# A change to a kernel

A Trainium2 kernel in raw Bass. Each change is traced through the code before it is run; then its result is given, and at the end why.

## The inputs

From the reference program:

~~~python
D_MODEL = 1024
BATCH = 1
SEQ = 256
DEPTH = 2
HEAD_DIM = 64
MOBA_HEADS = 8
SB_HEADS = 8
MOBA_WIDTH = MOBA_HEADS * HEAD_DIM
SB_WIDTH = SB_HEADS * HEAD_DIM
ATTN_IN = 3 * (MOBA_WIDTH + SB_WIDTH)
ATTN_OUT = MOBA_WIDTH + SB_WIDTH
MOBA_BLOCK = 256
MOBA_TOPK = 3
MOBA_Q_CHUNK = 32
SB_Q_BLOCK = 128
ROPE_THETA = 500000.0
ROPE_DIMS = HEAD_DIM // 4
GDN_HEADS = 8
GDN_HEAD_DIM = 128
GDN_WIDTH = GDN_HEADS * GDN_HEAD_DIM
GDN_IN = 4 * GDN_WIDTH + 2 * GDN_HEADS
GDN_CONV = 4
GDN_CHUNK = 64
FFN_HIDDEN = -(-8 * D_MODEL // (3 * 256)) * 256
N_EVEN = (DEPTH + 1) // 2
N_ODD = DEPTH // 2
EPS = 1e-6
CTX_LEN = 256
GRID_W = 64
D_FF = 2816
N_MOD = 9
D_MIX = 1024
F_GROUPS = 4
F_GROUP_DIM = 64
F_W = F_GROUPS * F_GROUP_DIM
CONV_HEADS = 4
CONV_HEAD_DIM = 64
CONV_W = CONV_HEADS * CONV_HEAD_DIM
CONV_K = 3
MLA_HEADS = 8
QK_NOPE = 64
QK_ROPE = 32
V_DIM = 64
Q_LORA = 384
KV_LORA = 256
MLA_OUT = MLA_HEADS * V_DIM
ROPE_BASE = 10000.0
AXIS_ROPE = QK_ROPE // 2
Q_BLOCK = 128
def setup_inputs(seed=0):
    out = dict(first_inputs(seed))
    for name, value in second_inputs(seed + 1).items():
        if name != "x":
            out[name + "_2"] = value
    return out
def setup_inputs(seed=0):
    import zlib
    import numpy as np
    out = dict(_drawn_inputs(seed))
    spreads = {}
    factors = {'norm_mix_g': 2.749,
     'gdn_norm_g': 4.95,
     'ctx_2': 3.817,
     'ffn1_norm_2': 8.0,
     'mix_norm_2': 5.676,
     'q_norm_2': 38.927,
     'kv_norm_2': 41.057,
     'ffn2_norm_2': 42.153,
     'final_norm_2': 8.129}
    for name, (base, spread) in spreads.items():
        noise = np.random.default_rng([zlib.crc32(name.encode()), seed]).standard_normal(out[name].shape)
        drawn = base * np.exp(spread * noise) if base else spread * noise
        out[name] = jnp.asarray(drawn.astype(out[name].dtype))
    for name, factor in factors.items():
        out[name] = (out[name] * factor).astype(out[name].dtype)
    return out
~~~

## The kernel

This version passes the check below. Parts that the changes do not touch are left out, as marked.

~~~python
from contextlib import ExitStack
import numpy as np
import concourse.bass as bass
from concourse import mybir
F32 = mybir.dt.float32
F32R = mybir.dt.float32r
I32 = mybir.dt.int32
ACT = mybir.ActivationFunctionType
ALU = mybir.AluOpType
AX_X = mybir.AxisListType.X
P = 128
D = 1024
KD = D // P
T = 256
NT = T // P
FFN = 2816
EPS = 1e-6
NEG = -1e30
HEADS = 8
DH = 64
SCALE = DH ** -0.5
GD = 128
MLA_QK = 96
MLA_SCALE = float(MLA_QK) ** -0.5
F_DIM = 64
ROPE_THETA = 500000.0
MOD1, MOD2 = 6, 9
RING = 4
AHEAD = 3
BODY = 4
HALF = 512
ADA_A, ADA_B, NORM_BANK = 4, 5, 7
FFN_PARTS = ((0, 8), (8, 8), (16, 6))
# ... lines 34 to 93 left out
VECTOR_TILES = (
# ... lines 95 to 99 left out
def vector_columns():
    at = {}
    for n, rows in enumerate(VECTOR_TILES):
        col = n * P
        for name, count in rows:
            at[name] = col
            col += count
    return at
class Linear:
    def __init__(self, kind, weight, kt, n, tokens, row0=0, offsets=None, stride=BODY * P, loads=None, ada=None, **more):
        self.kind, self.weight, self.kt, self.n, self.tokens = kind, weight, kt, n, tokens
        self.row0, self.offsets, self.stride, self.loads, self.ada = row0, offsets, stride, loads, ada
        self.bodies = n // BODY
        self.more = more
        if loads is None and offsets is None:
            self.offsets = [k * P for k in range(BODY)]
    def pieces(self, j, b=None):
        if self.loads is not None:
            return self.loads[j]
        if b is None:
            b, j = j // BODY, j % BODY
        return [(0, b * self.stride + self.offsets[j], P)]
    def columns(self, j):
        return P if self.loads is None else max(a + n for a, _, n in self.loads[j])
def plan():
    st = [("setup",), ("modulation", "first", 0, 4)]
    def ffn(w_in, w_out, layer, tokens, norm, hosts):
        for n, (f0, nf) in enumerate(FFN_PARTS):
            cols = [f0 * P, FFN + f0 * P, (f0 + 1) * P, FFN + (f0 + 1) * P]
            st.append(Linear("swiglu", (w_in, layer), KD, 2 * nf, tokens, offsets=cols, stride=2 * P, ada=hosts[2 * n]))
            st.append(Linear("residual", (w_out, layer), nf, KD, tokens, row0=f0 * P, source="a", gate=norm,
                             last=n == len(FFN_PARTS) - 1, first=n == 0, ada=hosts[2 * n + 1]))
# ... lines 132 to 152 left out
    loads = [[(0, a, P)] for a in cols] + [[(32 * r, kr, 32) for r in range(4)]]
    for layer in range(2):
# ... lines 155 to 169 left out
NORMS = {"mix": ("first", "norm_mix_g", 0, 1.0), "ffn": ("first", "norm_ffn_g", 3, 1.0),
         "ffn1": ("second", "ffn1_norm_2", 0, 0.5), "mla": ("second", "mix_norm_2", 3, 1.0),
         "ffn2": ("second", "ffn2_norm_2", 6, 0.5)}
def number(stages):
    g = h_blocks = a_blocks = units = norms = subs = silus = sqs = ssqs = 0
    slot_dmas = [0] * RING
    tiles = []
# ... lines 177 to 233 left out
def build(nc, dram, out, stages):
    tiles = number(stages)
    table, const_at = constants()
    vec_at = vector_columns()
    with ExitStack() as stack:
        def sb(name, shape, dt=F32):
            return stack.enter_context(nc.sbuf_tensor(name, shape, dt))
        def sem(name):
            return stack.enter_context(nc.semaphore(name))
        SLOT = KD * P
# ... lines 244 to 249 left out
        ada_raw = sb("ada_raw", [P, 2, 2, HALF])
# ... lines 251 to 264 left out
        def at(name, kib, shape, dt=F32):
            offset = (base + 63) // 64 * 64 + int(kib * 1024)
            size = int(np.prod(shape[1:])) * 4
            assert offset + size <= limit, (name, offset + size - limit)
            return nc.alloc_sbuf_tensor_at(name, shape, dt, offset=offset)
# ... lines 270 to 321 left out
        ps = stack.enter_context(nc.psum_tensor("ps", [P, 8, 2 * T], F32))
        def const(name, k=None):
            a, n = const_at[name]
            return consts[:, a:a + n] if k is None else consts[:, a + k * T:a + (k + 1) * T]
# ... lines 326 to 340 left out
        s_ada_in = [sem(f"modulation_rows_loaded_{k}") for k in range(2)]
        s_ada_use = sem("modulation_rows_used")
# ... lines 343 to 360 left out
        def event(name):
            if name not in done:
                done[name] = sem(name)
            return done[name]
        count = {}
        def fires(eng, name, ins, n=1):
            ins.then_inc(event(name), n)
            count[name] = count.get(name, 0) + n
            return count[name]
        def w_rows(lin):
            name, layer = lin.weight
            r = dram[name][layer][lin.row0:lin.row0 + lin.kt * P, :]
            return r.rearrange("(k p) n -> p k n", p=P)
        def streams(tokens):
            return range(tokens // T)
        def cols(c):
            return slice(c * T, (c + 1) * T)
        def over_bodies(eng, lin, turns, emit, first=0):
            if turns - first >= 2:
                with eng.Fori(first, turns) as b:
                    emit(b)
            else:
                for b in range(first, turns):
                    emit(b)
        steps = {"act": [act_chain, 0], "dve": [dve_chain, 0], "pool": [pool_chain, 0]}
        def link(eng, ins, who):
            steps[who][1] += 1
            ins.then_inc(steps[who][0], 1)
            eng.wait_ge(*steps[who])
        def spread(a, n):
            return a.unsqueeze(1).to_broadcast([P, n, a.shape[-1]])
        def tiles_before(st):
            i = next(n for n, s in enumerate(stages) if s is st)
            return sum(s.n for s in stages[:i] if isinstance(s, Linear))
        def units_before(st):
            n = 0
            for s in stages:
                if s is st:
                    return n
                if isinstance(s, Linear):
                    n += s.ada[2] if s.ada else 0
                elif s[0] == "modulation":
                    n += s[3]
        def blk(j, n=1):
            return proj[:, j * T:(j + n) * T]
        def rows_of(u):
            r = (u % 2) * DH
            q = u // 2 if u < 8 else 12 + (u - 8) // 2
            return slice(r, r + DH), q, q + 4
# ... lines 410 to 476 left out
            def exps(u):
                act.wait_ge(event("scores_scaled"), u + 1)
                s, p = sc[:, u % 2], pr[:, u % 2]
                if u < 8:
                    nc.scalar.activation(p[:, 0:P], s[:, 0:P], ACT.Exp, bias=stat[:, u, 2:3], accum_out=stat[:, u, 4:5])
                    nc.scalar.activation(p[:, P:3 * P], s[:, P:3 * P], ACT.Exp, bias=stat[:, u, 3:4],
                                         accum_out=stat[:, u, 5:6]).then_inc(event("exps"), 1)
                else:
                    link(act, nc.scalar.activation(p, s, ACT.Abs), "act")
                    link(act, nc.scalar.activation(p, p, ACT.Exp, scale=-1.0), "act")
                    nc.scalar.activation(p, p, ACT.Ln, bias=1.0).then_inc(event("exps"), 1)
            def out_weights(u):
                if u < 8:
                    act.wait_ge(event("middle"), u + 1)
                    nc.scalar.copy(pt[:, u % 2], ps[:, 2 + u % 2, 0:3 * P]).then_inc(event("weights_out"), 1)
                else:
                    act.wait_ge(event("log_weights"), u - 7)
                    nc.scalar.activation(pt[:, u % 2], scn[:, u % 2], ACT.Exp).then_inc(event("weights_out"), 1)
# ... lines 495 to 503 left out
        def attention_vector(dve, st):
            V = nc.vector
# ... lines 506 to 510 left out
            def front(u):
                dve.wait_ge(event("scores"), u + 1)
                if u >= 2:
                    dve.wait_ge(event("probs"), u - 1)
                s, bank = sc[:, u % 2], ps[:, u % 2, 0:3 * P]
                if u < 8:
                    link(dve, V.scalar_tensor_tensor(out=s, in0=bank, scalar=SCALE, in1=const("causal"), op0=ALU.mult, op1=ALU.add), "dve")
                    V.tensor_reduce(stat[:, u, 0:1], s[:, 0:P], AX_X, ALU.max)
                    link(dve, V.tensor_reduce(stat[:, u, 1:2], s[:, P:3 * P], AX_X, ALU.max), "dve")
                    V.tensor_scalar(stat[:, u, 2:4], stat[:, u, 0:2], -1.0, None, ALU.mult).then_inc(event("scores_scaled"), 1)
                else:
                    V.tensor_scalar(s, bank, SCALE, None, ALU.mult).then_inc(event("scores_scaled"), 1)
            def probabilities(u):
                dve.wait_ge(event("exps"), u + 1)
                s, p = sc[:, u % 2], pr[:, u % 2]
                if u < 8:
                    link(dve, V.reciprocal(stat[:, u, 6:8], stat[:, u, 4:6]), "dve")
                    V.tensor_scalar(p[:, 0:P], p[:, 0:P], stat[:, u, 6:7], None, ALU.mult)
                    V.tensor_scalar(p[:, P:3 * P], p[:, P:3 * P], stat[:, u, 7:8], None, ALU.mult).then_inc(event("probs"), 1)
                else:
                    link(dve, V.scalar_tensor_tensor(out=p, in0=s, scalar=0.0, in1=p, op0=ALU.max, op1=ALU.add), "dve")
                    V.tensor_tensor(p, p, const("valid"), ALU.mult).then_inc(event("probs"), 1)
            def log_weights(u):
                dve.wait_ge(event("middle"), u + 1)
                dve.wait_ge(event("sb_masked"), u - 7)
                V.tensor_tensor(scn[:, u % 2], scn[:, u % 2], ps[:, 2 + u % 2, 0:3 * P], ALU.subtract).then_inc(event("log_weights"), 1)
            for i in range(18):
# ... lines 538 to 543 left out
                if i >= 3 and i % 2:
                    b = (i - 3) // 2
                    dve.wait_ge(event("att_hi"), b + 1)
                    V.tensor_tensor(h_lo[:, b, 0:T], ps[:, 4 + b % 2, 0:T], h_hi[:, b, 0:T].bitcast(F32), ALU.subtract).then_inc(s_h, 1)
        def attention_gpsimd(pool, st):
            pool.wait_ge(s_rope, 2)
            for j in range(8):
                pool.wait_ge(event("rotated"), j // 2 + 1)
                nc.gpsimd.tensor_tensor(blk(j), blk(j), rope[:, 0, :], ALU.mult).then_inc(event("rope_cos_part"), 1)
            for u in range(8, 16):
                pool.wait_ge(event("scores_scaled"), u + 1)
                if u >= 10:
                    pool.wait_ge(event("weights_out"), u - 1)
                nc.gpsimd.tensor_tensor(scn[:, u % 2], sc[:, u % 2], const("invalid"), ALU.add).then_inc(event("sb_masked"), 1)
        GROUPS = 4
        def head_t(kind, h, c=None):
            b = blk(8 * kind + h)
            return b if c is None else b[:, c * P:(c + 1) * P]
# ... lines 562 to 578 left out
            def prepare(gr):
                pe.wait_ge(event("gate_rows_in"), gr + 1)
                if gr:
                    pe.wait_ge(event("group_prepared"), gr)
                mm(ps[:, 0, :], ones, d_a[:].rearrange("p m n -> p (m n)"), start=True, stop=True)
                mm(ps[:, 1, :], ones, d_b[:].rearrange("p m n -> p (m n)"), start=True, stop=True)
                for m in range(4):
                    h, c = 2 * gr + m // 2, m % 2
                    mm(ps[:, 2, m * P:(m + 1) * P], head_t(1, h, c), head_t(1, h, c), start=True, stop=True)
                    last = mm(ps[:, 3, m * P:(m + 1) * P], head_t(1, h, c), head_t(0, h, c), start=True, stop=True)
                last.then_inc(event("group_products"), 1)
            def merge(G, level, s):
                n = (G * 7 + level) * 2 + s
                pe.wait_ge(event("merge_masked"), n + 1)
                if level == 0:
                    pe.wait_ge(event("group_prepared"), 2 * G + 2)
                else:
                    pe.wait_ge(event("merged"), n - 1)
                for m in range(4):
                    last = mm(ps[:, s, m * P:(m + 1) * P], inv_m[:, s, m], inv_x[:, s, m], start=True, stop=True)
                last.then_inc(event("merge_bx"), 1)
            def merge2(G, level, s):
                n = (G * 7 + level) * 2 + s
                pe.wait_ge(event("merge_bx_copied"), n + 1)
                for m in range(4):
                    if level < 6:
                        mm(ps[:, 2 + s, m * P:(m + 1) * P], inv_y[:, s, m], inv_t[:, s, m], start=True, stop=True)
                for m in range(4):
                    last = mm(ps[:, 4 + s, m * P:(m + 1) * P], inv_t[:, s, m], inv_y[:, s, m], start=True, stop=True)
                last.then_inc(event("merge_xbx"), 1)
# ... lines 609 to 654 left out
        def delta_silus(st):
            i = next(n for n, s in enumerate(stages) if s is st)
            return stages[i - 1].silu0 + stages[i - 1].n
        def delta_scalar(act, st):
            A = nc.scalar.activation
# ... lines 660 to 696 left out
        def qk_rstd(act, j):
            act.wait_ge(event("qk_sums"), j + 1)
            if j >= 2:
                act.wait_ge(event("qk_normed"), j - 1)
            r = tmp[:, 2 * (j % 2):2 * (j % 2) + 2].rearrange("p a n -> p (a n)")
            link(act, nc.scalar.activation(r, ps[:, 2 + j % 2, :], ACT.Ln, bias=const("eps")), "act")
            nc.scalar.activation(r, r, ACT.Exp, scale=-0.5).then_inc(event("qk_rstd"), 1)
        def delta_vector(dve, st):
            V = nc.vector
# ... lines 706 to 753 left out
            def merged(G, level, s):
                n = (G * 7 + level) * 2 + s
                dve.wait_ge(event("merge_xbx"), n + 1)
                if level < 6:
                    V.tensor_tensor(inv_x[:, s], inv_x[:, s], ps[:, 2 + s, :].rearrange("p (m n) -> p m n", m=4), ALU.subtract)
                V.tensor_tensor(inv_y[:, s], inv_y[:, s], ps[:, 4 + s, :].rearrange("p (m n) -> p m n", m=4), ALU.subtract).then_inc(event("merged"), 1)
# ... lines 760 to 794 left out
            for G in range(2):
# ... lines 796 to 801 left out
                finish(2 * G + 1)
        def delta_gpsimd(pool, st):
            for G in range(2):
                for level in range(7):
                    for s in range(2):
                        n = (G * 7 + level) * 2 + s
                        pool.wait_ge(event("group_prepared"), 2 * G + 2)
                        if level:
                            pool.wait_ge(event("merge_bx"), n - 1)
                        nc.gpsimd.tensor_tensor(inv_m[:, s], inv_l[:, s], spread(const(f"merge{level}"), 4), ALU.mult).then_inc(event("merge_masked"), 1)
        def mixer_base(st):
            return 0 if st[1] == 0 else 1
# ... lines 814 to 835 left out
        def fourier_tokens(pe, st, i):
            mm = nc.tensor.matmul
            b = 4 * mixer_base(st)
            pe.wait_ge(event("fourier_copied"), b + i + 1)
            if i >= 2:
                pe.wait_ge(event("mixed_lo"), b + i - 1)
            m = fm[:, i % 2]
            for t in range(NT):
                mm(ps[:, 2 + i % 2, 0:T], m[:, t, 0:P], const("dft_cos", t), start=(t == 0), stop=False)
                last = mm(ps[:, 2 + i % 2, 0:T], m[:, t, P:T], const("dft_sin", t), start=False, stop=(t == NT - 1))
            last.then_inc(event("fourier_done"), 1)
# ... lines 847 to 850 left out
            def fourier_out(i):
                f, c = i % 2, i // 2
                act.wait_ge(event("fourier_done"), b + i + 1)
                nc.scalar.copy(h_hi[:, f, cols(c)], ps[:, 2 + i % 2, 0:T]).then_inc(event("mixed_hi"), 1)
# ... lines 855 to 874 left out
        def latent_parts(n_s):
            return ([(11 + k, 3 + k, c) for k in range(2) for c in range(2)],
                    [(8 + k, k, c) for k in range(3) for c in range(n_s)])
        def lat_base(st):
            return 0 if mixer_base(st) == 0 else 10
        def mixer_vector(dve, st):
            V = nc.vector
# ... lines 882 to 884 left out
            dve.wait_ge(s_evac, tiles_before(st))
            def squares(i, first, n, tok):
                V.tensor_tensor(sq[:, i, 0:tok], proj2[:, first, 0:tok], proj2[:, first, 0:tok], ALU.mult)
                for k in range(1, n):
                    link(dve, V.tensor_tensor(tmp2[:, 0:tok], proj2[:, first + k, 0:tok], proj2[:, first + k, 0:tok], ALU.mult), "dve")
                    last = V.tensor_tensor(sq[:, i, 0:tok], sq[:, i, 0:tok], tmp2[:, 0:tok], ALU.add)
                    if k < n - 1:
                        link(dve, last, "dve")
                last.then_inc(event("latents_squared"), 1)
# ... lines 894 to 896 left out
            def fourier_lo(i):
                f, c = i % 2, i // 2
                dve.wait_ge(event("mixed_hi"), b + i + 1)
                V.tensor_tensor(h_lo[:, f, cols(c)], ps[:, 2 + i % 2, 0:T], h_hi[:, f, cols(c)].bitcast(F32), ALU.subtract).then_inc(event("mixed_lo"), 1)
# ... lines 901 to 907 left out
                def lo(k):
                    _, dst, c = parts[k]
                    dve.wait_ge(event("latent_hi"), n0 + k + 1)
                    V.tensor_tensor(lat_lo[:, dst, cols(c)], tmp[:, (n0 + k) % 4], lat_hi[:, dst, cols(c)].bitcast(F32), ALU.subtract).then_inc(event("lat_written"), 1)
# ... lines 912 to 938 left out
        def mla_units(st):
            units = [(h, 0, 0, 2 * T) for h in range(HEADS)]
            return units + ([(h, T, T, T) for h in range(HEADS)] if st[1] == 0 else [])
        def mla_base(st):
            return 0 if st[1] == 0 else 16
# ... lines 944 to 960 left out
            def scores(i):
                h, q0, k0, nk = units[i]
                if i >= 2:
                    pe.wait_ge(event("mla_exps"), b0 + i - 1)
                for t in range(NT):
                    last = mm(ps[:, 2 * (i % 2) + t, 0:nk], qh[0:MLA_QK, h, q0 + t * P:q0 + (t + 1) * P], kv[0:MLA_QK, h, k0:k0 + nk],
                              start=True, stop=True)
                last.then_inc(event("mla_scores"), 1)
            def middle(i):
                _, _, _, nk = units[i]
                pe.wait_ge(event("mla_probs"), b0 + i + 1)
                if i >= 1:
                    pe.wait_ge(event("mla_copied_act"), b0 + i)
                    pe.wait_ge(event("mla_copied_dve"), b0 + i)
                for t in range(NT):
                    for k in range(nk // P):
                        last = tr(ps[:, 4 + t, k * P:(k + 1) * P], p2[:, i % 2, t, k * P:(k + 1) * P], ident)
                last.then_inc(event("mla_turned"), 1)
            def values(i):
                h, q0, k0, nk = units[i]
                pe.wait_ge(event("mla_copied_act"), b0 + i + 1)
                pe.wait_ge(event("mla_copied_dve"), b0 + i + 1)
                if i % 2 == 0 and i >= 4:
                    pe.wait_ge(s_h, st[2] + i // 2 - 1)
                r = slice((i % 2) * DH, (i % 2 + 1) * DH)
                for k in range(nk // P):
                    last = mm(ps[r, 6 + (i // 2) % 2, 0:T], v_tok2[:, k0 // P + k, h * DH:(h + 1) * DH], pt2[:, i % 2, k], start=(k == 0), stop=(k == nk // P - 1))
                if i % 2:
                    last.then_inc(event("mla_pair"), 1)
# ... lines 990 to 997 left out
        def mla_scalar(act, st):
# ... lines 999 to 1005 left out
            def exps(i):
                _, _, _, nk = units[i]
                act.wait_ge(event("mla_max"), b0 + i + 1)
                for t in range(NT):
                    last = nc.scalar.activation(p2[:, i % 2, t, 0:nk], ps[:, 2 * (i % 2) + t, 0:nk], ACT.Exp, scale=MLA_SCALE,
                                                bias=stat2[:, i, 2 + t:3 + t], accum_out=stat2[:, i, 4 + t:5 + t])
                last.then_inc(event("mla_exps"), 1)
            for i in range(n + 2):
                if i < n:
                    exps(i)
                if 1 <= i < n + 1:
                    nk = units[i - 1][3]
                    act.wait_ge(event("mla_turned"), b0 + i)
                    nc.scalar.copy(pt2[:, (i - 1) % 2, 0:nk // P, 0:P], ps[:, 4, 0:nk].rearrange("p (k n) -> p k n", n=P)).then_inc(event("mla_copied_act"), 1)
                if i >= 3 and i % 2:
                    b = (i - 3) // 2
                    act.wait_ge(event("mla_pair"), b0 // 2 + b + 1)
                    nc.scalar.copy(h_hi[:, 4 + b % 4, cols(b // 4)], ps[:, 6 + b % 2, 0:T]).then_inc(event("mla_hi"), 1)
        def mla_vector(dve, st):
            V = nc.vector
            units, b0, L = mla_units(st), mla_base(st), mixer_base(st)
            for h in range(HEADS):
# ... lines 1028 to 1032 left out
                V.tensor_tensor(q, q, rot2[r, h % 2], ALU.add).then_inc(event("q_roped"), 1)
            n = len(units)
            def maxima(i):
                _, _, _, nk = units[i]
                dve.wait_ge(event("mla_scores"), b0 + i + 1)
                for t in range(NT):
                    last = V.tensor_reduce(stat2[:, i, t:t + 1], ps[:, 2 * (i % 2) + t, 0:nk], AX_X, ALU.max)
                link(dve, last, "dve")
                V.tensor_scalar(stat2[:, i, 2:4], stat2[:, i, 0:2], -MLA_SCALE, None, ALU.mult).then_inc(event("mla_max"), 1)
            def probabilities(i):
                _, _, _, nk = units[i]
                dve.wait_ge(event("mla_exps"), b0 + i + 1)
                link(dve, V.reciprocal(stat2[:, i, 6:8], stat2[:, i, 4:6]), "dve")
                for t in range(NT):
                    p = p2[:, i % 2, t, 0:nk]
                    last = V.tensor_scalar(p, p, stat2[:, i, 6 + t:7 + t], None, ALU.mult)
                last.then_inc(event("mla_probs"), 1)
            for i in range(n + 2):
                if i < n:
                    maxima(i)
                if 1 <= i < n + 1:
# ... lines 1054 to 1056 left out
                    V.tensor_copy(pt2[:, (i - 1) % 2, 0:nk // P, P:T], ps[:, 5, 0:nk].rearrange("p (k n) -> p k n", n=P)).then_inc(event("mla_copied_dve"), 1)
                if i >= 3 and i % 2:
                    b = (i - 3) // 2
                    dve.wait_ge(event("mla_hi"), b0 // 2 + b + 1)
                    d = (slice(None), 4 + b % 4, cols(b // 4))
                    V.tensor_tensor(h_lo[d], ps[:, 6 + b % 2, 0:T], h_hi[d].bitcast(F32), ALU.subtract).then_inc(s_h, 1)
        def lat_blocks(lin):
            i = next(n for n, s in enumerate(stages) if s is lin)
            total = 0
            for s in stages[:i]:
                if not isinstance(s, Linear) and s[0] == "mixer":
                    total += 4 + 3 * (1 if s[1] else 2)
            return total
        block = stack.enter_context(nc.Block())
        @block.sync
        def _(sp):
            sp.dma_start(consts[:], dram["constants"]).then_inc(s_in, 16)
            sp.dma_start(x_in[:], dram["x"][0].rearrange("(t p) d -> p t d", p=P)).then_inc(s_in, 16)
            sp.dma_start(ctx_in[:], dram["ctx_2"][0].rearrange("(t p) d -> p t d", p=P)).then_inc(s_in, 16)
            sp.dma_start(pos_i[:], dram["positions"].to_broadcast([P, T])).then_inc(s_in, 16)
            sp.dma_start(heads_c[:, 0, :], dram["gdn_a_log"].to_broadcast([P, HEADS])).then_inc(s_in, 16)
            sp.dma_start(heads_c[:, 1, :], dram["gdn_dt_bias"].to_broadcast([P, HEADS])).then_inc(s_in, 16)
            sp.wait_ge(s_zero, 1)
            n = 0
            for t, rows in enumerate(VECTOR_TILES):
                r = 0
                for name, k in rows:
                    src = {"b_mod_2": lambda: dram["b_mod_2"][0:1], "b_mod_2'": lambda: dram["b_mod_2"][1:2]}.get(name, lambda: dram[name])()
                    rank = len(src.shape)
                    letters = "abc"[:rank]
                    flat = src.rearrange(" ".join(letters) + " -> (" + " ".join(letters) + ")") if rank > 1 else src
                    sp.dma_start(vec_in[r:r + k, t, :], flat.rearrange("(r q) -> r q", q=P)).then_inc(s_in, 16)
                    r += k
                    n += 1
            def load(lin, j, b):
                g = lin.g0 + (j if b is None else BODY * b + j)
                first = lin.g0 + j
                slot = first % RING
                if not (isinstance(g, int) and g < RING):
                    sp.wait_ge(s_lo, g - RING + 1)
                rows = w_rows(lin)
                dst = raw[:, slot, 0:lin.kt * P].rearrange("p (k n) -> p k n", k=lin.kt)
                for to, col, n in lin.pieces(j, b):
                    src = rows[:, :, bass.ds(col, n)]
                    sp.dma_start(dst[:, :, to:to + n], src).then_inc(s_raw[slot], 16)
            for st in stages:
                if not isinstance(st, Linear):
                    continue
                if st.loads is None and st.bodies >= 2:
                    peel = 1 if st.g0 == 0 else 0
                    for j in range(peel * BODY):
                        load(st, j, None)
                    over_bodies(sp, st, st.bodies, lambda b: [load(st, k, b) for k in range(BODY)], peel)
                else:
                    for j in range(st.n):
                        load(st, j, None)
            if any(not isinstance(s, Linear) and s[0] == "norm" and s[1] == "final" for s in stages):
                sp.wait_ge(s_outc, 2)
            sp.dma_start(out[0].rearrange("(t p) d -> p t d", p=P), y_out[:]).then_inc(s_out, 16)
            sp.wait_ge(s_out, 16)
        @block.gpsimd
        def _(pool):
            def unit(which, first, n, unit0, b):
                name, per = ("ada_w", 2 * MOD1) if which == "first" else ("w_mod_2", 2 * MOD2)
                layer, u = first // per, first % per
                w = dram[name][layer].rearrange("(k p) n -> p k n", p=P)
                for k in range(4):
                    if k >= 2 or not (isinstance(b, int) and unit0 + b == 0):
                        pool.wait_ge(s_ada_use, KD * (unit0 + b) + 2 * (k - 1))
                    pool.dma_start(ada_raw[:, k % 2], w[:, 2 * k:2 * k + 2, bass.ds((u + b) * HALF, HALF)]).then_inc(s_ada_in[k % 2], 16)
            n_units = 0
            for st in stages:
                if isinstance(st, Linear):
                    if st.ada:
                        which, first, n = st.ada
                        u0 = n_units
                        if n >= 2:
                            with pool.Fori(0, n) as b:
                                unit(which, first, n, u0, b)
                        else:
                            unit(which, first, n, u0, 0)
                        n_units += n
                elif st[0] == "modulation":
                    for b in range(st[3]):
                        unit(st[1], st[2], st[3], n_units, b)
                    n_units += st[3]
                elif st[0] == "attention":
                    attention_gpsimd(pool, st)
                elif st[0] == "delta":
                    delta_gpsimd(pool, st)
        @block.tensor
        def _(pe):
            mm, tr = nc.tensor.matmul, nc.tensor.transpose
            def tile(lin, j, b, h_waits):
                g = lin.g0 + (j if b is None else BODY * b + j)
                slot = (lin.g0 + j) % RING
                m = P if b is not None else lin.columns(j)
                n = lin.tokens
                src = lin.more.get("source", "h")
                s0 = lin.more.get("source0", 0)
                hi, lo = {"h": (h_hi, h_lo), "a": (a_hi, a_lo), "lat": (lat_hi, lat_lo)}[src]
                pe.wait_ge(s_lo, g + 1)
                if not (isinstance(g, int) and g < RING):
                    pe.wait_ge(s_evac, g - RING + 1)
                for k in range(lin.kt):
                    if h_waits is not None:
                        pe.wait_ge(*h_waits(k))
                    for w, v in ((w_hi, hi), (w_lo, hi), (w_hi, lo)):
                        last = mm(ps[0:m, slot, 0:n], w[:, slot, k * P:k * P + m], v[:, s0 + k, 0:n],
                                  start=(k == 0 and w is w_hi and v is hi), stop=(k == lin.kt - 1 and v is lo))
                last.then_inc(s_tile, 1)
            def unit_sums(lin_ada, unit0, b):
                dual = lin_ada[0] == "second"
                pe.wait_ge(s_ada_use, KD * (unit0 + b + 1))
                if not (isinstance(b, int) and unit0 + b == 0):
                    pe.wait_ge(s_mod, unit0 + b)
                for c in range(2 if dual else 1):
                    for q in range(4):
                        last = tr(ps[:, ADA_A + c, q * P:(q + 1) * P], ada_acc[:, c, q * P:(q + 1) * P], ident)
                last.then_inc(s_ada_T, 1)
            def waits(lin):
                src = lin.more.get("source", "h")
                if src == "a":
                    return lambda k: (s_alo, lin.a0 - lin.kt + k + 1)
                if src == "lat":
                    total = lat_blocks(lin)
                    return lambda k: (event("lat_written"), total)
                i = next(n for n, s in enumerate(stages) if s is lin)
                prev = stages[i - 1]
                if not isinstance(prev, Linear) and prev[0] == "norm":
                    per = prev[3] // T
                    return lambda k: (s_h, prev[4]["h"] + per * (k + 1))
                return lambda k: (s_h, lin.h_need)
            def linear(lin):
                w = waits(lin)
                def body(b):
                    for k in range(BODY):
                        tile(lin, k, b, w if k == 0 else None)
                    if lin.ada and lin.ada[2] == lin.bodies:
                        unit_sums(lin.ada, lin.unit0, b)
                if lin.loads is None and lin.bodies >= 2 and not (lin.ada and lin.ada[2] != lin.bodies):
                    peel = 1 if lin.g0 == 0 else 0
                    for j in range(peel * BODY):
                        tile(lin, j, None, w if j == 0 else None)
                    if peel and lin.ada:
                        unit_sums(lin.ada, lin.unit0, 0)
                    over_bodies(pe, lin, lin.bodies, body, peel)
                else:
                    for j in range(lin.n):
                        tile(lin, j, None, w if j == 0 else None)
                        if lin.ada and j % BODY == BODY - 1 and j // BODY < lin.ada[2]:
                            unit_sums(lin.ada, lin.unit0, j // BODY)
            for st in stages:
                if isinstance(st, Linear):
                    linear(st)
                elif st[0] == "setup":
                    pe.wait_ge(s_in, 16 * (6 + sum(len(r) for r in VECTOR_TILES)))
                    for t in range(4):
                        last = tr(ps[:, 0, t * P:(t + 1) * P], vec_in[:, t, :], ident)
# ... lines 1216 to 1223 left out
                    pe.wait_ge(s_vec, 1)
                elif st[0] == "modulation":
                    for b in range(st[3]):
                        unit_sums((st[1],), 0, b)
# ... lines 1228 to 1246 left out
                elif st[0] == "mla":
                    mla_tensor(pe, st)
        def tile_of(g):
            return tiles[g] if g < len(tiles) else None
        def steps_of(eng, lin, epilogue, split, after_body):
            def straight(j):
                epilogue(lin, j, None)
                nxt = tile_of(lin.g0 + j + AHEAD)
                if nxt:
                    split(nxt[0], nxt[1], None)
            loops = lin.bodies - 1 if lin.loads is None and lin.bodies >= 3 else 0
            def body(b):
                for k in range(BODY):
                    epilogue(lin, k, b)
                    split(lin, k + AHEAD, b)
                    after_body(lin, k, b)
# ... lines 1263 to 1271 left out
        def split_index(lin, j, b):
            g = lin.g0 + (j if b is None else BODY * b + j)
            return g, (lin.g0 + j) % RING
        def raw_count(lin, j, b):
            if b is None:
                return 16 * lin.dmas[j]
            return 16 * (lin.dmas[j % BODY] + j // BODY) + 16 * b
        @block.scalar
        def _(act):
            A = nc.scalar.activation
            def split(lin, j, b):
                g, slot = split_index(lin, j, b)
                n = lin.kt * P
                act.wait_ge(s_raw[slot], raw_count(lin, j, b))
                if not (isinstance(g, int) and g < RING):
                    act.wait_ge(s_tile, g - RING + 1)
                nc.scalar.copy(w_hi[:, slot, 0:n], raw[:, slot, 0:n]).then_inc(s_hi, 1)
            def epilogue(lin, j, b):
                g, slot = split_index(lin, j, b)
                n = lin.tokens
                act.wait_ge(s_hi, g + AHEAD if b is not None else min(g + AHEAD, len(tiles)))
                if lin.kind == "swiglu":
                    if j % 2 == 0:
# ... lines 1295 to 1312 left out
            for st in stages:
                if isinstance(st, Linear):
                    steps_of(act, st, epilogue, split, lambda *a: None)
                elif st[0] == "setup":
                    act.wait_ge(s_in, 16 * (6 + sum(len(r) for r in VECTOR_TILES)))
                    act.wait_ge(s_ang, 1)
                    A(rope[:, 1, :], ang[:, 0, :], ACT.Sin).then_inc(s_rope, 1)
# ... lines 1320 to 1357 left out
        def _(dve):
            V = nc.vector
            def split(lin, j, b):
                g, slot = split_index(lin, j, b)
                n = lin.kt * P
                dve.wait_ge(s_hi, g + 1)
                V.tensor_tensor(w_lo[:, slot, 0:n], raw[:, slot, 0:n], w_hi[:, slot, 0:n].bitcast(F32), ALU.subtract).then_inc(s_lo, 1)
            def mod_columns(which, c, u, n, b=None):
                t = mod1[:] if which == "first" else mod2[:, c]
                return t[:, 4 * u:4 * u + n] if b is None else t[:, bass.ds(b * 4 + 4 * u, n)]
            def ada_rows(which, k, u_run, b):
                dual = which == "second"
                total = u_run + b
                dve.wait_ge(s_ada_in[k % 2], total * 32 + (k // 2 + 1) * 16)
                if k == 0 and not (isinstance(total, int) and total == 0):
                    dve.wait_ge(s_mod, total)
                for i in range(2):
                    row = 2 * k + i
                    for c in range(2 if dual else 1):
                        col = (c + 1 if dual else 0) * KD + row
                        if row:
                            if c == 0:
                                dve.wait_ge(s_ada_use, total * KD + row)
                            last = V.scalar_tensor_tensor(out=ada_acc[:, c], in0=ada_raw[:, k % 2, i], scalar=cond[:, col:col + 1],
                                                          in1=ada_acc[:, c], op0=ALU.mult, op1=ALU.add)
                        else:
                            last = V.tensor_scalar(ada_acc[:, c], ada_raw[:, k % 2, i], cond[:, col:col + 1], None, ALU.mult)
                    last.then_inc(s_ada_use, 1)
            def ada_sum(which, first, u_run, b):
                dual = which == "second"
                dve.wait_ge(s_ada_T, u_run + b + 1)
                for c in range(2 if dual else 1):
                    dst = mod_columns(which, c, first, 4, b)
                    last = V.tensor_reduce(dst, ps[:, ADA_A + c, :].rearrange("p (q n) -> p q n", q=4), AX_X, ALU.add)
                last.then_inc(s_mod, 1)
            def after_body(lin, k, b):
                if lin.ada and (not isinstance(b, int) or b < lin.ada[2]):
                    ada_rows(lin.ada[0], k, lin.unit0, b)
                    if k == BODY - 1:
                        ada_sum(lin.ada[0], lin.ada[1], lin.unit0, b)
            def epilogue(lin, j, b):
# ... lines 1399 to 1401 left out
                kind = lin.kind
                dve.wait_ge(s_lo, g + AHEAD if b is not None else min(g + AHEAD, len(tiles)))
                if kind == "swiglu":
                    pair = j // 2 if b is None else 2 * b + j // 2
# ... lines 1406 to 1446 left out
                elif kind == "mixer_in":
                    V.tensor_copy(proj2[:, lin.more["first"] + j, 0:n], bank).then_inc(s_evac, 1)
                elif kind == "query":
                    V.tensor_copy(qh[0:MLA_QK, j, 0:n], ps[0:MLA_QK, slot, 0:n]).then_inc(s_evac, 1)
                elif kind == "key_value":
                    V.tensor_copy(kv[:, j, 0:n], bank).then_inc(s_evac, 1)
            def squares(lin, k):
                n = lin.tokens
                dve.wait_ge(s_sq, lin.sq0 + k + 1)
                add_squares(k, n)
            def add_squares(k, n):
                if k == 0:
                    last = V.tensor_copy(ssq[:, 0:n], sq[:, 0, 0:n])
                else:
                    last = V.tensor_tensor(ssq[:, 0:n], ssq[:, 0:n], sq[:, k % 2, 0:n], ALU.add)
                if k == KD - 1:
                    last.then_inc(s_ssq, 1)
                else:
                    link(dve, last, "dve")
            def gates_of(lin):
                which, layer = lin.more["gate"]
                stack_, _, i, factor = NORMS[which]
                dve.wait_ge(s_mod, lin.unit0)
                for c in streams(lin.tokens):
                    m, bias = modulation(stack_, layer, i + 2, c)
                    if factor == 1.0:
                        last = V.tensor_tensor(coef[:, c, 2], m, bias, ALU.add)
                    else:
                        link(dve, V.tensor_tensor(coef[:, c, 3], m, bias, ALU.add), "dve")
                        last = V.tensor_scalar(coef[:, c, 2], coef[:, c, 3], factor, None, ALU.mult)
                link(dve, last, "dve")
            def modulation(stack_, layer, i, c):
                if stack_ == "first":
                    return mod1[:, (MOD1 * layer + i) * KD:(MOD1 * layer + i + 1) * KD], \
                        vec[:, vec_at["ada_b"] + (MOD1 * layer + i) * KD:][:, 0:KD]
                a = vec_at["b_mod_2'" if layer else "b_mod_2"] + i * KD
                return mod2[:, c, (MOD2 * layer + i) * KD:(MOD2 * layer + i + 1) * KD], vec[:, a:a + KD]
            for st in stages:
                if isinstance(st, Linear):
                    if st.kind == "residual":
                        if st.more["first"]:
                            gates_of(st)
                        if st.more["last"]:
                            def epi(lin, j, b):
                                epilogue(lin, j, b)
                                if j:
                                    squares(lin, j - 1)
                            steps_of(dve, st, epi, split, after_body)
                            squares(st, KD - 1)
                            continue
                    steps_of(dve, st, epilogue, split, after_body)
                elif st[0] == "setup":
                    V.memset(vec_in[:], 0.0).then_inc(s_zero, 1)
                    dve.wait_ge(s_in, 16 * (6 + sum(len(r) for r in VECTOR_TILES)))
                    link(dve, V.tensor_copy(ang[:, 2, :], pos_i[:]), "dve")
                    link(dve, V.tensor_scalar(ang[:, 0, :], ang[:, 2, :], const("freq"), None, ALU.mult), "dve")
                    magic = 12582912.0
                    link(dve, V.tensor_scalar(ang[:, 1, :], ang[:, 0, :], 1.0 / (2 * np.pi), magic, ALU.mult, ALU.add), "dve")
                    link(dve, V.tensor_scalar(ang[:, 1, :], ang[:, 1, :], magic, None, ALU.subtract), "dve")
                    c1 = 6.28125
                    c2 = float(np.float32(np.round((2 * np.pi - c1) * 2 ** 19) / 2 ** 19))
                    c3 = float(np.float32(2 * np.pi - c1 - c2))
                    for cc_ in (c1, c2, c3):
                        link(dve, V.scalar_tensor_tensor(out=ang[:, 0, :], in0=ang[:, 1, :], scalar=-cc_, in1=ang[:, 0, :], op0=ALU.mult, op1=ALU.add), "dve")
                    link(dve, V.tensor_scalar(ang[:, 0, :], ang[:, 0, :], 3.1415925, -3.1415925, ALU.min, ALU.max), "dve")
                    link(dve, V.tensor_scalar(ang[:, 2, :], ang[:, 0, :], -1.0, None, ALU.mult), "dve")
                    V.tensor_tensor(ang[:, 1, :], ang[:, 0, :], ang[:, 2, :], ALU.max).then_inc(s_ang, 1)
                    dve.wait_ge(s_vecT, 1)
                    V.tensor_copy(vec[:], ps[:, 0, :]).then_inc(s_vec, 1)
                    for k in range(KD):
                        dve.wait_ge(s_xT, k + 1)
                        V.tensor_copy(x[:, k, :], ps[:, 1 + k % 4, :]).then_inc(s_xcopy, 1)
                    dve.wait_ge(s_cond, 1)
                    for k in range(KD):
                        dve.wait_ge(s_sq, k + 1)
                        if k == 0:
                            last = V.tensor_copy(ssq[:], sq[:, 0, :])
                        else:
                            last = V.tensor_tensor(ssq[:], ssq[:], sq[:, k % 2, :], ALU.add)
                        if k == KD - 1:
                            last.then_inc(s_ssq, 1)
                        else:
                            last.then_inc(event("input_squares_added"), 1)
                            dve.wait_ge(event("input_squares_added"), k + 1)
                    for g in range(min(AHEAD, len(tiles))):
                        split(*tile_of(g), None)
                elif st[0] == "modulation":
                    for b in range(st[3]):
                        for k in range(4):
                            ada_rows(st[1], k, 0, b)
                        ada_sum(st[1], st[2], 0, b)
                elif st[0] == "norm":
                    mode, which, tokens, a0 = st[1:]
                    if mode == "mod":
                        name, layer = which
                        stack_, gain, i, _ = NORMS[name]
                        dve.wait_ge(s_mod, units_before(st))
                        for c in streams(tokens):
                            m, bias = modulation(stack_, layer, i + 1, c)
                            V.tensor_tensor(coef[:, c, 3], m, bias, ALU.add)
                            m, bias = modulation(stack_, layer, i, c)
                            link(dve, V.tensor_tensor(coef[:, c, 1], m, bias, ALU.add), "dve")
                            g = vec_at[gain] + KD * layer
                            link(dve, V.scalar_tensor_tensor(out=coef[:, c, 0], in0=coef[:, c, 3], scalar=1.0, in1=vec[:, g:g + KD],
                                                             op0=ALU.add, op1=ALU.mult), "dve")
                    dve.wait_ge(s_rstd, a0["n"] + 1)
                    if mode == "mod":
                        parts = [(k, c) for k in range(KD) for c in streams(tokens)]
                        i0 = a0["subs"]
                        def lo(m):
                            k, c = parts[m]
                            dve.wait_ge(s_nhi, i0 + m + 1)
                            V.scalar_tensor_tensor(out=h_lo[:, k, cols(c)], in0=tmp[:, (i0 + m) % 4], scalar=coef[:, c, 1, k:k + 1],
                                                   in1=h_hi[:, k, cols(c)].bitcast(F32), op0=ALU.add, op1=ALU.subtract).then_inc(s_h, 1)
                        for m, (k, c) in enumerate(parts):
                            if m >= 4:
                                dve.wait_ge(s_h, a0["h"] + m - 3)
                            V.scalar_tensor_tensor(out=tmp[:, (i0 + m) % 4], in0=x[:, k, cols(c)], scalar=coef[:, c, 0, k:k + 1],
                                                   in1=rstd[:, cols(c)], op0=ALU.mult, op1=ALU.mult).then_inc(s_nt, 1)
                            if m >= 2:
                                lo(m - 2)
                        lo(len(parts) - 2)
                        lo(len(parts) - 1)
                    elif mode == "replace":
                        g = vec_at["final_norm_g"]
                        def add(k):
                            dve.wait_ge(s_sq, a0["sq"] + k + 1)
                            if k == 0:
                                last = V.tensor_copy(ssq[:, 0:T], sq[:, 0, 0:T])
                            else:
                                last = V.tensor_tensor(ssq[:, 0:T], ssq[:, 0:T], sq[:, k % 2, 0:T], ALU.add)
                            if k == KD - 1:
                                last.then_inc(s_ssq, 1)
                            else:
                                last.then_inc(event("middle_added"), 1)
                                dve.wait_ge(event("middle_added"), k + 1)
# ... lines 1583 to 1606 left out
_INS = ["x", "c", "positions", "ada_w", "ada_b", "norm_mix_g", "norm_ffn_g", "attn_w_in", "attn_w_out", "gdn_w_in",
        "gdn_conv_w", "gdn_a_log", "gdn_dt_bias", "gdn_norm_g", "gdn_w_out", "ffn_w_in", "ffn_w_out",
        "final_norm_g", "c_2", "ctx_2", "c_ctx_2", "w_mod_2", "b_mod_2", "ffn1_norm_2", "ffn1_w_in_2", "ffn1_w_out_2",
        "mix_norm_2", "w_in_2", "conv_w_2", "q_norm_2", "w_uq_2", "kv_norm_2", "w_ukv_2", "w_out_2", "ffn2_norm_2",
        "ffn2_w_in_2", "ffn2_w_out_2", "final_norm_2"]
def kernel(**inputs):
    import concourse.bacc as bacc
    from concourse.bass_utils import run_bass_kernel_spmd
    arrays = {name: np.ascontiguousarray(inputs[name]) for name in _INS}
    arrays["constants"] = constants()[0]
    nc = bacc.Bacc("TRN2", target_bir_lowering=False, num_devices=1)
    dram = {name: nc.dram_tensor(f"in_{name}", list(a.shape), mybir.dt.from_np(a.dtype), kind="ExternalInput").ap()
            for name, a in arrays.items()}
    out = nc.dram_tensor("out", [1, T, D], F32, kind="ExternalOutput").ap()
    build(nc, dram, out, plan())
    r = run_bass_kernel_spmd(nc, [{f"in_{name}": a for name, a in arrays.items()}], core_ids=[0])
    return r.results[0]["out"]
~~~

## The check

Each version is built for the chip and then run in the instruction-level simulator with its race detector on. The run must end, and the outputs must be finite and agree with the reference within bounds. A version can fail by a data race, a semaphore race, a deadlock, NaN or inf, wrong values, a read of memory that it has not written, or a refusal by the build. The simulator fills memory that was never written with NaN and refuses most reads of bytes that still belong to an earlier tile. The race detector takes semaphore waits and drains, with what follows from them, as order. Queue order serves between TensorE's matmuls and transposes, except in the row-tile case below; on another engine it does not order a compute instruction's write after an earlier compute instruction's read, whatever the distance. It also counts as data races, when nothing orders them, two engines on one PSUM bank and 32-partition quadrant, reads included; two matmuls from different row tiles of one tiling mode into one bank and quadrant; and two Pool instructions in which different Q7 cores both read or both write the same 16 partitions, the cores being counted from each operand's start partition. A wait on an engine's compute instruction covers its earlier compute instructions. Most reads of SBUF or PSUM bytes last written under another tensor's name are refused, padding included.

## Change 1, to the kernel above

~~~diff
--- before.py
+++ after.py
@@ -1099,47 +1099,49 @@
                 for to, col, n in lin.pieces(j, b):
                     src = rows[:, :, bass.ds(col, n)]
                     sp.dma_start(dst[:, :, to:to + n], src).then_inc(s_raw[slot], 16)
+            def unit_pair(ada, k, u):
+                which, first, unit0 = ada
+                name, per = ("ada_w", 2 * MOD1) if which == "first" else ("w_mod_2", 2 * MOD2)
+                layer, column = first // per, first % per - unit0
+                w = dram[name][layer].rearrange("(k p) n -> p k n", p=P)
+                if k >= 2 or not (isinstance(u, int) and u == 0):
+                    sp.wait_ge(s_ada_use, KD * u + 2 * (k - 1))
+                sp.dma_start(ada_raw[:, k % 2], w[:, 2 * k:2 * k + 2, bass.ds((u + column) * HALF, HALF)]).then_inc(s_ada_in[k % 2], 16)
+            pending = None
             for st in stages:
+                if not isinstance(st, Linear) and st[0] == "modulation":
+                    for u in range(st[3]):
+                        for k in range(KD // 2):
+                            unit_pair((st[1], st[2], 0), k, u)
+                        if u < len(tiles) and u < BODY:
+                            load(*tiles[u], None)
                 if not isinstance(st, Linear):
                     continue
-                if st.loads is None and st.bodies >= 2:
-                    peel = 1 if st.g0 == 0 else 0
-                    for j in range(peel * BODY):
+                hosted = st.ada[2] if st.ada else 0
+                ada = (st.ada[0], st.ada[1], st.unit0) if st.ada else None
+                for j in range(BODY if st.loads is None else st.n):
+                    if st.g0 + j >= stages[1][3]:
                         load(st, j, None)
-                    over_bodies(sp, st, st.bodies, lambda b: [load(st, k, b) for k in range(BODY)], peel)
-                else:
-                    for j in range(st.n):
-                        load(st, j, None)
+                    if pending and j < BODY:
+                        unit_pair(pending[0], j, pending[1])
+                pending = None
+                if st.loads is None:
+                    with_unit = min(hosted + 1, st.bodies)
+                    over_bodies(sp, st, with_unit, lambda b: [(load(st, k, b), unit_pair(ada, k, b + (st.unit0 - 1))) for k in range(BODY)], 1)
+                    over_bodies(sp, st, st.bodies, lambda b: [load(st, k, b) for k in range(BODY)], max(with_unit, 1))
+                if hosted and hosted == st.bodies:
+                    pending = (ada, st.unit0 + hosted - 1)
+            for k in range(BODY if pending else 0):
+                unit_pair(pending[0], k, pending[1])
             if any(not isinstance(s, Linear) and s[0] == "norm" and s[1] == "final" for s in stages):
                 sp.wait_ge(s_outc, 2)
             sp.dma_start(out[0].rearrange("(t p) d -> p t d", p=P), y_out[:]).then_inc(s_out, 16)
             sp.wait_ge(s_out, 16)
         @block.gpsimd
         def _(pool):
-            def unit(which, first, n, unit0, b):
-                name, per = ("ada_w", 2 * MOD1) if which == "first" else ("w_mod_2", 2 * MOD2)
-                layer, u = first // per, first % per
-                w = dram[name][layer].rearrange("(k p) n -> p k n", p=P)
-                for k in range(4):
-                    if k >= 2 or not (isinstance(b, int) and unit0 + b == 0):
-                        pool.wait_ge(s_ada_use, KD * (unit0 + b) + 2 * (k - 1))
-                    pool.dma_start(ada_raw[:, k % 2], w[:, 2 * k:2 * k + 2, bass.ds((u + b) * HALF, HALF)]).then_inc(s_ada_in[k % 2], 16)
-            n_units = 0
             for st in stages:
                 if isinstance(st, Linear):
-                    if st.ada:
-                        which, first, n = st.ada
-                        u0 = n_units
-                        if n >= 2:
-                            with pool.Fori(0, n) as b:
-                                unit(which, first, n, u0, b)
-                        else:
-                            unit(which, first, n, u0, 0)
-                        n_units += n
-                elif st[0] == "modulation":
-                    for b in range(st[3]):
-                        unit(st[1], st[2], st[3], n_units, b)
-                    n_units += st[3]
+                    pass
                 elif st[0] == "attention":
                     attention_gpsimd(pool, st)
                 elif st[0] == "delta":
@@ -1528,13 +1530,13 @@
                         else:
                             last.then_inc(event("input_squares_added"), 1)
                             dve.wait_ge(event("input_squares_added"), k + 1)
-                    for g in range(min(AHEAD, len(tiles))):
-                        split(*tile_of(g), None)
                 elif st[0] == "modulation":
                     for b in range(st[3]):
                         for k in range(4):
                             ada_rows(st[1], k, 0, b)
                         ada_sum(st[1], st[2], 0, b)
+                    for g in range(min(AHEAD, len(tiles))):
+                        split(*tile_of(g), None)
                 elif st[0] == "norm":
                     mode, which, tokens, a0 = st[1:]
                     if mode == "mod":
~~~

### Trace

1. Inventory.
 - SP gains `unit_pair`: DMA into `ada_raw[:, k % 2]`, wait on `s_ada_use`, increment of `s_ada_in[k % 2]`.
 - SP's modulation stage now issues units 0..3, with `load(*tiles[u], None)` after each.
 - SP's Linear loop issues body 0 straight, skips tiles below `stages[1][3]`, places unit pairs behind loads one body late, and carries `pending` across Linears.
 - Pool loses `unit`, its loops and its waits.
 - DVE's first three `split` calls move from setup to the end of modulation.

2. Buffer reuse in `ada_raw`. For pair k of unit u, the wait is `KD * u + 2 * (k - 1)`. DVE's `ada_rows` increments `s_ada_use` twice per pair, so 8 per unit. Unit 0: k=0,1 have no wait, k=2 waits 2, k=3 waits 4. Unit 1: k=0 waits 6, k=1 waits 8. Each wait says that the pair two earlier, the last user of that half, is consumed. The same wait means DVE already passed its `s_ada_in` wait for that half, so only one DMA per semaphore is in flight. The Trainium skill warns that two in-flight DMAs sharing a semaphore can meet a wait early; that does not arise. Thresholds `total * 32 + (k // 2 + 1) * 16` match: unit 1, k=2 is 64, the fourth DMA on that semaphore.

3. Columns. `column = first % per - unit0`, and the offset is `(u + column) * HALF`. For u = unit0 + i this is `(first % per + i) * 512`, what Pool computed as `(u + b) * HALF`. In a loop, `b + (st.unit0 - 1)` with b from 1 gives i = b - 1, never negative. The operand is a plain DRAM to SBUF DMA of [128, 2, 512] into an F32 tile, the same memory as before; 256 runs of 2 KiB over 16 engines are far from the 65,535 descriptor limit. The input dtypes' construction is not printed, but SP already loads the other weights.

4. Start order. Does the first load cycle with modulation? SP issues unit 0 pairs 0 and 1, then waits for 2 and 4 uses. DVE reaches `ada_rows` after setup, which waits for `s_cond` and eight `s_sq`. With the old position, DVE setup would wait in `split` for `s_hi`, hence for tile 0, which now follows unit 0 pair 3; that cycle is closed by the moved split lines. ACT's first splits are in left-out lines. Their place relative to the squares is unseen; the old DVE order (squares, then splits) is consistent with either, and nothing printed shows ACT splitting before the squares. DVE and PE modulation steps (`ada_rows`, `unit_sums`, `ada_sum`) wait only for `s_ada_in`, `s_ada_use`, `s_ada_T` and `s_mod`, none of which ACT's splits supply.

5. First four tiles. Setup, then `("modulation", "first", 0, 4)`: `stages[1][3]` is 4. u = 0..3 load `tiles[0..3]`, as (Linear, j) pairs by the use `split(*tile_of(g), None)`. They go to slots 0..3 with no wait, as g < RING. The first Linear then skips j = 0..3 exactly. Body 1 tile 4 waits `s_lo` 1, which DVE posts after modulation, and SP has by then issued all four units. No double load and no missing load. DVE's tile splits still precede the norm stage.

6. A middle body b. SP order: tile 4b+k, then unit b-1 pair k. DVE order at body b, step k: epilogue, split of tile 4b+k+3, then `ada_rows` pair k of unit b.
 - The needed pair is issued behind tile 4(b+1)+k, whose wait is `s_lo` 4b+k+1. DVE has already made 4b+k+4 splits, so it passes.
 - The split at k=0 needs tile 4b+3, behind unit b-1 pair 2, which waits for unit b-1 pair 0; DVE consumed that in body b-1.
 - The split at k=1 needs tile 4b+4, behind unit b-1 pair 3, waiting for pair 1 of unit b-1: consumed.
 - The split at k=2 needs tile 4b+5, behind unit b pair 0, waiting for unit b-1 pair 2: consumed.
 - The split at k=3 needs tile 4b+6, behind unit b pair 1, waiting for unit b-1 pair 3: consumed.
 - The next k=0 needs tile 4b+7, behind unit b pair 2, waiting for pair 0 of unit b, consumed three steps before.
 No cycle arises. PE's `unit_sums` waits for all eight rows and DVE's `ada_sum` for PE, as before.

7. Last units. With hosted < bodies, `with_unit = hosted + 1`: bodies 1..hosted carry units 0..hosted-1, and the third loop runs from `with_unit`. With hosted == bodies, for instance 4, bodies 1..3 carry units 0..2 and unit 3 becomes `pending`, issued pair by pair behind the next Linear's first four loads. Those loads wait only for `s_lo` of tiles four earlier, which DVE has split under the AHEAD rule. Intervening norm or attention stages issue nothing on SP, and the `continue` keeps `pending`. The end loop flushes a pending unit that has no following Linear. With hosted = 0, `with_unit` is 1 and the lambda with `ada` None is never emitted. With bodies = 2, `over_bodies` uses an integer b = 1, and `load(st, k, 1)` forms the same g and slot.

8. Suspicion: a Linear with `loads` that hosts units. The new code gives such a Linear at most a pending last unit, so earlier ones would be lost and DVE would hang. The lines of `plan` that create loads and their `ada` are left out. The printed `ffn` hosts have `offsets`, so `loads` is None there. Nothing printed shows the bad combination; likewise a loads-None Linear whose n is not a multiple of 4 is not shown. `number` and the tail of `steps_of` are also unseen.

9. Removed Pool waits. Did Pool's later work lean on them? `attention_gpsimd` waits for `s_rope` 2, `rotated`, then `scores_scaled`; ACT had waited for `s_in` before `s_rope`, so `rope` and the constants are loaded. The first `scn` write follows `scores_scaled`, which is on a DVE compute instruction, and a wait on an engine's compute instruction covers its earlier compute instructions, so it is at least as late as any `s_ada_use` from an earlier Linear. `delta_gpsimd` waits for `group_prepared` before each product; its increment is left out, but PE and Pool use it as the end of a group's preparation, later than the preceding Linear. No printed order disappears.

10. Raw slots and PSUM. Tile 4 overwrites slot 0 after `s_lo` 1: DVE's read follows `s_hi`, so ACT's read is also done. PE's transposes keep banks 4 and 5, and no PSUM access moves. `w_lo` is written later, but PE still waits `s_lo` g+1.

11. Weighing. The riskiest new access is the hosted DMA behind a blocking SP queue; it closes by `sp.wait_ge(s_ada_use, KD * u + 2 * (k - 1))` against DVE's order in step 6, and at start by the moved splits. The residual risk is a hang through left-out plan lines or ACT's setup order. The forecast is a pass.

Verdict before the run: it passes the check (chance of passing: 83 in 100).

### Result

The version passed the check.

## Why change 1 passed

A near version deadlocked:

~~~text
DeadlockException: Deadlock detected!
simulate(): machine quiescent with 40 timeline(s) still parked — deadlock:
  core 0 I-11328: parked on SemWait { wait: SyncWait { sync_type: semaphore, id: 109, ant_name: Some("raw_tile_loaded_0"), wait_mode: sem_ge_imm, wait_value: Some(16), wait_reg: None }, receive_overhead_ns: 8 }
  core 0 I-132: parked on SemWait { wait: SyncWait { sync_type: semaphore, id: 119, ant_name: Some("modulation_rows_used"), wait_mode: sem_ge_imm, wait_value: Some(2), wait_reg: None }, receive_overhead_ns: 0 }
[cut]
~~~

From that version to this one:

~~~diff
--- before.py
+++ after.py
@@ -1114,4 +1114,6 @@
                         for k in range(KD // 2):
                             unit_pair((st[1], st[2], 0), k, u)
+                        if u < len(tiles) and u < BODY:
+                            load(*tiles[u], None)
                 if not isinstance(st, Linear):
                     continue
@@ -1119,5 +1121,6 @@
                 ada = (st.ada[0], st.ada[1], st.unit0) if st.ada else None
                 for j in range(BODY if st.loads is None else st.n):
-                    load(st, j, None)
+                    if st.g0 + j >= stages[1][3]:
+                        load(st, j, None)
                     if pending and j < BODY:
                         unit_pair(pending[0], j, pending[1])
@@ -1129,4 +1132,6 @@
                 if hosted and hosted == st.bodies:
                     pending = (ada, st.unit0 + hosted - 1)
+            for k in range(BODY if pending else 0):
+                unit_pair(pending[0], k, pending[1])
             if any(not isinstance(s, Linear) and s[0] == "norm" and s[1] == "final" for s in stages):
                 sp.wait_ge(s_outc, 2)
@@ -1526,6 +1531,4 @@
                             last.then_inc(event("input_squares_added"), 1)
                             dve.wait_ge(event("input_squares_added"), k + 1)
-                    for g in range(min(AHEAD, len(tiles))):
-                        split(*tile_of(g), None)
                 elif st[0] == "modulation":
                     for b in range(st[3]):
@@ -1533,4 +1536,6 @@
                             ada_rows(st[1], k, 0, b)
                         ada_sum(st[1], st[2], 0, b)
+                    for g in range(min(AHEAD, len(tiles))):
+                        split(*tile_of(g), None)
                 elif st[0] == "norm":
                     mode, which, tokens, a0 = st[1:]
~~~

The place that could most easily break is the start. SP now issues the modulation rows, and unit 0 pair 2 waits for `s_ada_use` 2 (`KD * u + 2 * (k - 1)`), which only DVE's `ada_rows` posts. Tile 0's load stands behind that wait on the SP queue.

In the near version, DVE's first three splits stood at the end of setup. `dve.wait_ge(s_hi, g + 1)` needs ACT's copy of tile 0, and that copy needs `raw_tile_loaded_0` 16. The message shows the two ends: I-132, likely SP, parked on `modulation_rows_used` 2, and I-11328, likely ACT's split, parked on `raw_tile_loaded_0` 16. DVE's own park is likely among the cut lines.

The version that passes places `split(*tile_of(g), None)` after `ada_sum` in the modulation stage, so DVE posts the rows first. By the printed code that move alone breaks the cycle. Loading tile u behind unit u still leaves tile 0 behind the wait for 2, so the interleaving would not have been enough (not run). The rule comes from the code: SP blocks in queue order at a wait, so whatever satisfies that wait must not need a later SP load.

The trace in hindsight. Step 4 decided it: it found the cycle through DVE's old split position, which the near version's message matches. Step 6: "consumed three steps before" is false: pair 0 of unit b is consumed at k=0 of body b, four steps before k=0 of body b+1. The conclusion stands. The other printed numbers recount: waits 2, 4, 6, 8, threshold 64, 256 runs, `s_lo` 4b+k+1 against 4b+k+4 splits.

Step 4 (ACT's setup order), step 8 (`plan`, `number`, `steps_of`) and step 9 (the increment of `group_prepared`) rested in part on left-out lines. The pass settles for the simulator that none of them hangs or races; it settles nothing about the chip.

To carry over. When DMA issue moves to a queue that also carries other loads, take each blocking wait on it, find the engine that satisfies it, and check that this engine does not first wait for a load queued behind. Check the first trip before any steady-state trip.
